# A change to a kernel

A Trainium2 kernel in raw Bass. Each change is traced through the code before it is run; then its result is given, and at the end why.

## The inputs

From the reference program:

~~~python
D_MODEL = 1024
BATCH = 1
SEQ = 512
DEPTH = 4
N_MIXERS = 3
N_HEADS = 16
HEAD_DIM = 64
Q_DIM = N_HEADS * HEAD_DIM
N_KV_HEADS = 4
GQA_GROUP = N_HEADS // N_KV_HEADS
WINDOW = 128
BLOCK = 128
GMLP_WIDTH = D_MODEL
GMLP_CHUNK = 128
GMLP_GROUPS = 8
GMLP_GROUP_DIM = GMLP_WIDTH // GMLP_GROUPS
KV_RANK = 128
IDX_HEADS = 8
IDX_DIM = 64
TOPK_MAX = 256
REL_BUCKETS = 32
REL_MAX_DIST = 128
D_FF = 2816
CONV_WIDTH = 3
EPS = 1e-6
SWA_IN = (N_HEADS + 2 * N_KV_HEADS) * HEAD_DIM
DSA_SPLITS = (Q_DIM, Q_DIM + KV_RANK, Q_DIM + KV_RANK + IDX_HEADS * IDX_DIM, Q_DIM + KV_RANK + IDX_HEADS * IDX_DIM + IDX_DIM)
DSA_IN = DSA_SPLITS[3] + IDX_HEADS
kernel_name = 'hybrid_swa_gmlp_dsa_convffn'
~~~

The reference program's inputs, by name, type and shape:

~~~text
x: float32 [1, 512, 1024]
rel_bias: float32 [32, 16]
l0_norm_pre_mix: float32 [1024]
l0_norm_post_mix: float32 [1024]
l0_attn_w_in: float32 [1024, 1536]
l0_attn_sinks: float32 [16]
l0_attn_w_out: float32 [1024, 1024]
l0_norm_pre_ffn: float32 [1024]
l0_norm_post_ffn: float32 [1024]
l0_ffn_w_up: float32 [1024, 5632]
l0_ffn_conv_w: float32 [3, 5632]
l0_ffn_conv_b: float32 [5632]
l0_ffn_w_down: float32 [2816, 1024]
l1_norm_pre_mix: float32 [1024]
l1_norm_post_mix: float32 [1024]
l1_gmlp_w_in: float32 [1024, 2048]
l1_gmlp_ln_g: float32 [1024]
l1_gmlp_ln_b: float32 [1024]
l1_gmlp_w_s: float32 [8, 128, 128]
l1_gmlp_b_s: float32 [8, 128]
l1_gmlp_w_out: float32 [1024, 1024]
l1_norm_pre_ffn: float32 [1024]
l1_norm_post_ffn: float32 [1024]
l1_ffn_w_up: float32 [1024, 5632]
l1_ffn_conv_w: float32 [3, 5632]
l1_ffn_conv_b: float32 [5632]
l1_ffn_w_down: float32 [2816, 1024]
l2_norm_pre_mix: float32 [1024]
l2_norm_post_mix: float32 [1024]
l2_dsa_w_in: float32 [1024, 1736]
l2_dsa_kv_norm: float32 [128]
l2_dsa_kidx_norm: float32 [64]
l2_dsa_w_uk: float32 [128, 16, 64]
l2_dsa_w_uv: float32 [128, 16, 64]
l2_dsa_w_out: float32 [1024, 1024]
l2_norm_pre_ffn: float32 [1024]
l2_norm_post_ffn: float32 [1024]
l2_ffn_w_up: float32 [1024, 5632]
l2_ffn_conv_w: float32 [3, 5632]
l2_ffn_conv_b: float32 [5632]
l2_ffn_w_down: float32 [2816, 1024]
l3_norm_pre_mix: float32 [1024]
l3_norm_post_mix: float32 [1024]
l3_attn_w_in: float32 [1024, 1536]
l3_attn_sinks: float32 [16]
l3_attn_w_out: float32 [1024, 1024]
l3_norm_pre_ffn: float32 [1024]
l3_norm_post_ffn: float32 [1024]
l3_ffn_w_up: float32 [1024, 5632]
l3_ffn_conv_w: float32 [3, 5632]
l3_ffn_conv_b: float32 [5632]
l3_ffn_w_down: float32 [2816, 1024]
~~~

## The kernel

This version passes the check below. Parts that the changes do not touch are left out, as marked.

~~~python
import math
from contextlib import ExitStack
import numpy as np
import concourse.bass as bass
from concourse import mybir
P = 128
D = 1024
SEQ = 512
DEPTH = 4
KT = D // P
TT = SEQ // P
HEADS = 16
HD = 64
KV_HEADS = 4
PAIRS = HEADS // 2
FF = 2816
FFT = FF // P
# ... lines 18 to 23 left out
EPS = 1e-6
RING = 4
RAW = 4
AHEAD = RING
KINDS = [i % 3 for i in range(DEPTH)]
# ... lines 29 to 34 stand in the diff
BASE = [sum(LAYER_SLABS[:i]) for i in range(DEPTH)]
DOWN = [b + n - DOWN_SLOTS for b, n in zip(BASE, LAYER_SLABS)]
SLABS = sum(LAYER_SLABS)
UNITS = PAIRS * TT
DOUBLES = UNITS // 2
# ... lines 40 to 56 left out
        tables.append(rows)
    return np.concatenate(tables, axis=1)
def build(nc, slabs, x_in, gains, conv, sinks, rel_bias, onehot, wsT, ln_g, ln_b, b_s, kv_g, kidx_g, out):
    f32, f32r, bf16 = mybir.dt.float32, mybir.dt.float32r, mybir.dt.bfloat16
    ALU = mybir.AluOpType
# ... lines 62 to 67 stand in the diff
            return ctx.enter_context(nc.sbuf_tensor(name, shape, dt))
        def sem(name):
            return ctx.enter_context(nc.semaphore(name))
# ... lines 71 to 77 stand in the diff
        act = sb("act", [P, 24, SEQ])
        act_r = nc.alloc_sbuf_tensor_at("act_r", [P, 24, SEQ], f32r, offset=act_at)
        a_hi = sb("a_hi", [P, 2, SEQ], f32r)
        a_lo = sb("a_lo", [P, 2, SEQ], f32r)
        vbuf = sb("vbuf", [P, TT, D])
        work_at = nc.sbuf_base
        work = sb("work", [P, 4, D])
        work_r = nc.alloc_sbuf_tensor_at("work_r", [P, 4, D], f32r, offset=work_at)
        bias_at = nc.sbuf_base
        bias = sb("bias", [P, HEADS, 2 * P])
        bias_r = nc.alloc_sbuf_tensor_at("bias_r", [P, HEADS, 2 * P], f32r, offset=bias_at)
        g_post_at = nc.sbuf_base
        g_post = sb("g_post", [P, D])
        g_post_r = nc.alloc_sbuf_tensor_at("g_post_r", [P, D], f32r, offset=g_post_at)
        g_pre_at = nc.sbuf_base
# ... lines 93 to 98 stand in the diff
        sink_sb = sb("sink_sb", [P, 2, HEADS])
        nsink = sb("nsink", [P, 2, HEADS])
        kv_gain = sb("kv_gain", [P, P])
        kidx_gain = sb("kidx_gain", [P, HD])
        rb_sb = sb("rb_sb", [BUCKETS, HEADS])
        ss = sb("ss", [P, 16])
# ... lines 105 to 116 left out
        ps = ctx.enter_context(nc.psum_tensor("ps", [P, 8, SEQ], f32))
        raw_in = [sem(f"raw_in{r}") for r in range(RAW)]
        hi_made = sem("hi_made")
        lo_made = sem("lo_made")
# ... lines 121 to 123 left out
        w_used = sem("w_used")
        x_loaded = [sem(f"x_loaded{t}") for t in range(TT)]
        consts_in = sem("consts_in")
# ... lines 127 to 147 left out
        xn_made = sem("xn_made")
        xn_T = sem("xn_T")
        h_hi_made = sem("h_hi_made")
        h_made = sem("h_made")
        tap2 = sem("tap2")
        tap1 = sem("tap1")
        tap0 = sem("tap0")
        silu_done = sem("silu_done")
        gated = sem("gated")
        a_hi_made = sem("a_hi_made")
        a_made = sem("a_made")
        s_made = sem("s_made")
# ... lines 160 to 165 stand in the diff
        op_lo = sem("op_lo")
        t1_hi = sem("t1_hi")
        t1_lo = sem("t1_lo")
        s1_hi = sem("s1_hi")
# ... lines 170 to 245 left out
        EXTRA = 3
        AFTER_POOL = {}
        for L in ATT:
            if KINDS[L] == 2:
                AFTER_POOL[BASE[L]] = BASE[L] + 20
        EARLY = 4
        SQUARES = TT + 2 * TT * (2 * DEPTH - 1) + TT - 1
        EARLY_TILES = {}
        for L, (b, kind) in enumerate(zip(BASE, KINDS)):
# ... lines 255 to 259 left out
        flat_bias = bias.rearrange("p h s -> p (h s)")
        flat_vbuf = vbuf.rearrange("p t d -> p (t d)")
        def early_raw(c):
            n = max(b for b in EARLY_TILES if b <= c)
            if n in BASE:
                return act[:, 8 + 2 * (c - n):10 + 2 * (c - n), :].rearrange("p a b -> p (a b)")
            return flat_bias[:, (c - n) * D:(c - n + 1) * D]
        def passed(c):
# ... lines 268 to 279 stand in the diff
            n = DOWN[L] - (DOWN_SLOTS - FFT) * L
            return n + 2 * (c - n - FFT - STEPS) + 1 if c >= n + FFT else c
        def summed(c):
            return any(n <= c < n + FFT for n in DOWN)
# ... lines 284 to 301 left out
        HALF = SEQ // 2
        def quarters(j):
            return [flat_act[:, 2 * SEQ * j + HALF * q:2 * SEQ * j + HALF * (q + 1)] for q in range(4)]
        def s1_place(j):
            return flat_bias[:, 3 * SEQ + HALF * j:3 * SEQ + HALF * (j + 1)] if j < STEPS - 1 else flat_act[:, 0:HALF]
        def pa_place(j):
            return flat_vbuf[:, SEQ * j:SEQ * (j + 1)] if j < 8 else flat_bias[:, SEQ * (j - 8):SEQ * (j - 7)]
# ... lines 309 to 325 left out
        def s1_parts(j):
            if j < S1_AHEAD:
                start = 3 * SEQ + HALF * j
                return work_r[:, 2 + j // 4, HALF * (j % 4):HALF * (j % 4 + 1)], \
                    bias_r.rearrange("p h s -> p (h s)")[:, start:start + HALF]
            q = j - S1_AHEAD
            return h_hi[:, q, 0:HALF], h_lo[:, q, 0:HALF]
        def pa_parts(j):
            r = j % PA_RING
# ... lines 335 to 340 stand in the diff
            return act[:, 17 + 2 * i, :]
        def u3_place(i):
            return act[:, 13 + 2 * i, :]
        def t1_slot(L, j):
            return DOWN[L] + FFT + j
# ... lines 346 to 394 left out
        def sw_scores_of(d):
            bank = 2 * (d % 2)
# ... lines 397 to 407 left out
        def _(sp):
# ... lines 409 to 422 left out
            def ring_slabs(first, end):
                loops = (end - first) // RAW
                with sp.Fori(0, loops) as i:
                    for r in range(RAW):
                        ring(first + r, i)
                for c in range(first + RAW * loops, end):
                    ring(c)
            def early_slabs(n):
                sets = passed(n) - 1
                if sets:
                    sp.wait_ge(early_lo, EARLY * sets)
                if n in BASE:
                    sp.wait_ge(t1_lo, STEPS * BASE.index(n))
                for j in range(EARLY):
                    sp.dma_start(early_raw(n + j), slabs[dram(n + j)]).then_inc(early_in[j], 16)
            for L, kind in enumerate(KINDS):
                n1 = BASE[L] + IN_SLABS[kind] + OUT_SLABS
# ... lines 440 to 444 left out
                else:
                    if L == 0:
                        ring_slabs(EARLY, EARLY + RAW)
                        sp.wait_ge(rows_out, 32)
                        sp.dma_start(bias[:, :, :], bias_dram[0]).then_inc(bias_in, 16)
                        ring_slabs(EARLY + RAW, EARLY + 2 * RAW)
                        sp.dma_start(conv_sb[:, :, :, :], conv).then_inc(consts_in, 16)
                        sp.dma_start(kv_gain[:, :], kv_g.partition_broadcast(P)).then_inc(consts_in, 16)
                        sp.dma_start(kidx_gain[:, :], kidx_g.partition_broadcast(P)).then_inc(consts_in, 16)
                    ring_slabs(BASE[L] + EARLY + (2 * RAW if L == 0 else 0), n1)
                    if kind == 0:
                        sp.wait_ge(sw_added, 2 * DOUBLES * (ATT[L] // 2 + 1))
# ... lines 457 to 463 stand in the diff
                    ring(second_slot(L, j))
            sp.wait_ge(x_new, TT * 2 * DEPTH + 1)
            sp.dma_start(out[0, toks(TT - 1), SEQ:D], x[:, TT - 1, SEQ:D]).then_inc(out_done, 16)
            sp.wait_ge(out_done, 16 * (TT + 1))
        @block.gpsimd
        def _(pool):
# ... lines 470 to 484 left out
            def swa_probs(L):
# ... lines 486 to 491 left out
                def part(d):
# ... lines 493 to 521 left out
            def at_probs(n):
                for d in range(DOUBLES):
                    pool.wait_ge(at_recip, d + 1)
                    for i, b in enumerate(at_tiles(d)):
                        j, probs = 2 * (d % 2) + i, at_scored(d, i)
                        pool.tensor_tensor(probs, probs, rden[:, j, :].unsqueeze(2).to_broadcast([P, 2, (b + 1) * P]),
                                           ALU.mult).then_inc(at_norm, 1)
                    if d in (5, 7):
                        split_lo(n + 16 + d // 2, n + 17 + d // 2)
            def split_lo(n, end):
                pool.wait_ge(lo_made, made(n) - 1)
                for c in range(n, end):
# ... lines 534 to 552 stand in the diff
                    pool.wait_ge(op_lo, STEPS * L + j + 1)
                    pool.dma_start(t1_place(j), even[:, 0:SEQ]).then_inc(t1_first, 16)
                    pool.wait_ge(t1_first, t1_count(L, j))
                    pool.dma_start(t1_place(j), even[:, SEQ:D], accum_op=ALU.add).then_inc(t1_in, 16)
            for L, kind in enumerate(KINDS):
                if kind == 1:
# ... lines 559 to 563 left out
                if kind == 2:
# ... lines 565 to 569 left out
                    split_lo(BASE[L] + 8, BASE[L] + 14)
                    mask_bias(ATT[L])
                    split_lo(BASE[L] + 14, BASE[L] + 18)
                if kind == 0:
# ... lines 574 to 580 stand in the diff
            squares = [0]
            def split_hi(c, i=0):
                if isinstance(i, int):
                    c, i = c + 4 * i, 0
                    if c >= SLABS:
                        return
                sc.wait_ge(raw_in[raw_slot(c)], 64 // RAW * i + raw_count(c))
                if made(c) > RING:
                    sc.wait_ge(w_used, 4 * i + (c - (RING + EARLY if early(c - RING) else RING) + 1))
                if isinstance(i, int) and summed(c):
                    L = max(k for k in range(DEPTH) if DOWN[k] <= c)
                    j, odd = divmod(c - DOWN[L], 2)
                    sc.wait_ge(t_made, t_count(L, j, 3 + odd))
                sc.activation(w_hi[:, c % RING, :], raw[:, raw_slot(c), :], ACT.Copy).then_inc(hi_made, 1)
            def split_early(c):
                n = max(b for b in EARLY_TILES if b <= c)
                sc.wait_ge(early_in[c - n], 16 * passed(n))
                sc.activation(weight(0, c), early_raw(c), ACT.Copy).then_inc(early_hi, 1)
# ... lines 599 to 616 left out
            def norm_steps(k, n):
                post = k > 0
                def root(places, source, column, done):
# ... lines 620 to 624 left out
                    sc.activation(rt[:, column:column + 1], ss[:, column:column + 1], ACT.Sqrt,
                                  bias=eps[:, 0:1], scale=1.0 / D).then_inc(done, 1)
# ... lines 627 to 843 left out
            def dsa_in(L):
# ... lines 845 to 880 left out
                def evac_q(m, used):
                    sc.wait_ge(w_used, used)
                    sc.activation(act[:, Q_AT + m, :], ps[:, 4 + m % 4, :], ACT.Copy, scale=HD ** -0.5).then_inc(q_ev, 1)
                    split_hi(used - 1 + AHEAD)
                evac_q(0, n + 7)
                for o in range(16):
# ... lines 887 to 891 left out
                    sc.activation(dst, ps[:, o % 4, :], ACT.Copy).then_inc(kvp_ev, 1)
# ... lines 893 to 896 left out
            def ffn_up(L, n0):
                def tap(c, i, e):
                    n = 4 * i + (n0 + 2 * c)
                    sc.wait_ge(w_used, n + e + 1)
                    if not e and not (isinstance(i, int) and i == 0):
                        sc.wait_ge(gated, 2 * i + (FFT * L + c - 1))
                    sc.wait_ge(consts_in, 16 * EXTRA)
# ... lines 904 to 909 stand in the diff
                def pair(c, i=0):
                    tap(c, i, 0)
                    tap(c, i, 1)
# ... lines 913 to 925 stand in the diff
                operand(L, 1)
                pair(1, end - 1)
                s1(L, 4)
                s1(L, 5)
                operand(L, 2)
                s1(L, 6)
# ... lines 932 to 943 left out
            def operand(L, j):
                if j < STEPS - 1:
                    sc.wait_ge(s_made, 5 * ((STEPS - 1) * L + j + 1))
# ... lines 947 to 953 left out
            def s1(L, j):
# ... lines 955 to 959 left out
            def ffn_down(L, k):
# ... lines 961 to 963 left out
                def t1(j):
                    slot = t1_slot(L, j)
# ... lines 966 to 973 left out
                def pa(j):
# ... lines 975 to 977 left out
                    hi, _ = pa_parts(j)
# ... lines 979 to 1060 left out
            for L, kind in enumerate(KINDS):
# ... lines 1062 to 1078 left out
                n1 = n0 + IN_SLABS[kind]
# ... lines 1080 to 1090 left out
        def _(ve):
            def split_lo(c, i=0):
                if isinstance(i, int):
                    c, i = c + 4 * i, 0
                    if c >= SLABS:
                        return
                if c in AFTER_POOL.values() and isinstance(i, int) and i == 0:
                    ve.wait_ge(lo_made, made(c) - 1)
                ve.wait_ge(hi_made, 4 * i + made(c))
                ve.tensor_tensor(w_lo[:, c % RING, :], raw[:, raw_slot(c), :], w_hi[:, c % RING, :].bitcast(f32),
                                 ALU.subtract).then_inc(lo_made, 1)
            def split_early(c):
                ve.wait_ge(early_hi, early_made(c))
                ve.tensor_tensor(weight(1, c), early_raw(c), weight(0, c).bitcast(f32),
                                 ALU.subtract).then_inc(early_lo, 1)
            def norm_steps(k):
                p0, q0 = TT * (k - 1), TT * k
                if k == 0:
                    ve.wait_ge(gains_in, 16)
                else:
                    ve.wait_ge(gains_in, 32 * k + (16 if k < 2 * DEPTH else 0))
                def y(t):
                    ve.wait_ge(post_rt, p0 + t + 1)
# ... lines 1114 to 1119 stand in the diff
                def add(t):
                    ve.wait_ge(post_y, p0 + t + 1)
                    ve.tensor_tensor(x[:, t, :], x[:, t, :], work[:, 0, :], ALU.add).then_inc(x_new, 1)
                def norm(t):
                    ve.wait_ge(pre_rt, q0 + t + 1)
# ... lines 1125 to 1128 left out
                    ve.scalar_tensor_tensor(work[:, 2 + t % 2, :], x[:, t, :], rinv[:, 4 + t:5 + t], g_pre[:, :],
                                            ALU.mult, ALU.mult).then_inc(xn_made, 1)
                def lo(t):
                    ve.wait_ge(h_hi_made, q0 + t + 1)
                    ve.tensor_tensor(h_lo[:, :, toks(t)], ps[:, 2 * t:2 * t + 2, :].rearrange(
                        "p a (k t) -> p (a k) t", t=P), h_hi[:, :, toks(t)].bitcast(f32), ALU.subtract).then_inc(h_made, 1)
                def last_tile():
                    t = TT - 1
                    ve.wait_ge(squared, SQUARES + 1)
                    ve.tensor_scalar(ms[:, t:t + 1], ss[:, t:t + 1], 1.0 / D, EPS, ALU.mult, ALU.add).then_inc(tail_ms, 1)
                    ve.wait_ge(x_new, p0 + t)
                    for half in range(2):
                        ve.wait_ge(squared, SQUARES + 1 + half)
                        cols = slice(half * SEQ, (half + 1) * SEQ)
                        ve.tensor_tensor(work[:, 0, cols], ps[:, 2 * t + half, :], g_post[:, cols], ALU.mult).then_inc(tail_z, 1)
# ... lines 1144 to 1146 left out
                    for half in range(2):
                        ve.wait_ge(tail_z, half + 1)
                        cols = slice(half * SEQ, (half + 1) * SEQ)
# ... lines 1150 to 1152 left out
            def norms(k, n):
                y, add, norm, lo, last_tile = norm_steps(k)
# ... lines 1155 to 1162 left out
            def down(n0, tiles, a0, first=False):
                def a_part(c, i=0):
                    hi, lo = input_places(c, tiles)
# ... lines 1166 to 1390 left out
            def dsa_in(L):
# ... lines 1392 to 1445 left out
                for b in reversed(range(1, TT)):
                    ve.wait_ge(top_rep, (rounds - 1) * (TT - 1) + b)
                    ve.tensor_scalar(mask[:, b - 1, 0:(b + 1) * P], act[:, SC_AT + b - 1, 0:(b + 1) * P],
                                     0.5 * (FUTURE + TAKEN), MASKED, ALU.is_gt, ALU.mult).then_inc(mask_made, 1)
            def ffn_up(L, n0):
                def taps(c, i):
                    par = c % 2
                    u0 = 4 * i + (UP_SLABS * L + 2 * c)
                    for tap, done, before, sh in ((1, tap1, tap2, 1), (0, tap0, tap1, 2)):
                        for e in range(2):
                            y = work[:, par, e * SEQ + sh:(e + 1) * SEQ]
                            t = 4 * i + (2 * c + e)
# ... lines 1458 to 1463 stand in the diff
                    ve.tensor_tensor(act[:, 2 * i + c, :], work[:, c % 2, 0:SEQ], work[:, c % 2, SEQ:D],
                                     ALU.mult).then_inc(gated, 1)
                def pair(c, i=0):
                    taps(c, i)
# ... lines 1468 to 1479 stand in the diff
                s1(L, 1)
                first_sum(L, 0)
                s1(L, 2)
                s1(L, 3)
                operand(L, 1)
# ... lines 1485 to 1509 left out
            def s1(L, j):
                hi, lo = s1_parts(j)
                ve.wait_ge(s1_hi, STEPS * L + j + 1)
                ve.tensor_tensor(lo, s1_place(j), hi.bitcast(f32), ALU.subtract).then_inc(s1_lo, 1)
            def operand(L, j):
                hi, lo = op_parts(j)
                ve.wait_ge(op_hi, STEPS * L + j + 1)
                ve.tensor_tensor(lo, act[:, 2 * j:2 * j + 2, :], hi.bitcast(f32), ALU.subtract).then_inc(op_lo, 1)
            def first_sum(L, j):
                even = DOWN[L] + 2 * j
                b11, b12 = raw[:, raw_slot(even), 0:SEQ], raw[:, raw_slot(even), SEQ:D]
# ... lines 1521 to 1524 left out
            def odd_sum(L, j):
                even, odd = DOWN[L] + 2 * j, DOWN[L] + 2 * j + 1
                b12, b22 = raw[:, raw_slot(even), SEQ:D], raw[:, raw_slot(odd), SEQ:D]
                ve.wait_ge(raw_in[raw_slot(odd)], raw_count(odd))
                ve.tensor_tensor(b22, b22, b12, ALU.subtract).then_inc(t_made, 1)
            def next_sum(L, j):
                even, odd = DOWN[L] + 2 * j, DOWN[L] + 2 * j + 1
                b11, b12 = raw[:, raw_slot(even), 0:SEQ], raw[:, raw_slot(even), SEQ:D]
# ... lines 1533 to 1535 left out
            def last_sum(L, j):
                even, odd = DOWN[L] + 2 * j, DOWN[L] + 2 * j + 1
                b21, t2 = raw[:, raw_slot(odd), 0:SEQ], raw[:, raw_slot(even), SEQ:D]
                ve.wait_ge(t_made, t_count(L, j, 3))
                ve.tensor_tensor(b21, b21, t2, ALU.add).then_inc(t_made, 1)
            def ffn_down(L, k):
                n0, n = DOWN[L], DOWN[L] + DOWN_SLOTS
                def t1(j):
                    slot = t1_slot(L, j)
# ... lines 1545 to 1551 left out
                def pa(j):
                    hi, lo = pa_parts(j)
# ... lines 1554 to 1566 left out
                def c12(i):
                    ve.wait_ge(m_done, (TT - 1) * (k - 1) + i + 1)
                    ve.tensor_tensor(ps[:, 5 + 2 * i, :], ps[:, 2 * i + 1, :], p1_place(i), ALU.subtract).then_inc(c12_made, 1)
                def c22(i):
                    ve.wait_ge(c21_made, 2 * L + i + 1)
                    ve.wait_ge(c12_made, 2 * L + i + 1)
                    ve.tensor_tensor(ps[:, 2 * i + 1, :], ps[:, 2 * i + 1, :], d_place(i), ALU.subtract).then_inc(c22_made, 1)
# ... lines 1574 to 1683 left out
        def _(pe):
            def forward(c, i, bank, part=range(KT), cols=slice(0, SEQ)):
                s = c % RING
                if part[0] == 0:
                    pe.wait_ge(lo_made, 4 * i + made(c))
                for k in part:
                    hi, lo = w_hi[:, s, k * P:(k + 1) * P], w_lo[:, s, k * P:(k + 1) * P]
                    pe.matmul(ps[:, bank, cols], hi, h_hi[:, k, cols], start=k == 0, stop=False)
                    pe.matmul(ps[:, bank, cols], hi, h_lo[:, k, cols], start=False, stop=False)
                    last = pe.matmul(ps[:, bank, cols], lo, h_hi[:, k, cols], start=False, stop=k == KT - 1)
                if part[-1] == KT - 1:
                    last.then_inc(w_used, 1)
# ... lines 1696 to 2078 left out
            def dsa_in(L):
# ... lines 2080 to 2108 left out
                for o in range(16):
                    slab, m = n + 7 + o // 8, o % 8
                    s = slab % RING
                    if m == 0:
                        pe.wait_ge(lo_made, made(slab))
# ... lines 2114 to 2116 left out
                    if o < 8:
                        cols = slice(m * P, (m + 1) * P)
                        parts = [(w_hi[:, s, cols], a_hi[:, 0, :]), (w_hi[:, s, cols], a_lo[:, 0, :]),
                                 (w_lo[:, s, cols], a_hi[:, 0, :])]
                    else:
                        cols = slice((m % 2) * SEQ, (m % 2 + 1) * SEQ)
# ... lines 2123 to 2127 left out
                for m in range(1, PAIRS - 1):
# ... lines 2129 to 2131 left out
                        pe.wait_ge(q_ev, PAIRS * a + m - 3)
                    forward(n + 8 + m, 0, 4 + m % 4)
            def ffn_up(L, n0):
                def pair(c, i=0):
                    par = c % 2
# ... lines 2137 to 2145 stand in the diff
                def product(bank, parts, at, slot, cols, begin, end, onto=False):
                    hi, lo = parts
                    s = slot % RING
                    pe.matmul(ps[:, bank, :], hi[at], w_hi[:, s, cols], start=begin, stop=False, skip_group_check=onto)
                    pe.matmul(ps[:, bank, :], hi[at], w_lo[:, s, cols], start=False, stop=False, skip_group_check=onto)
                    return pe.matmul(ps[:, bank, :], lo[at], w_hi[:, s, cols], start=False, stop=end, skip_group_check=onto)
# ... lines 2152 to 2203 left out
                for i in range(2):
                    p1(j, i).then_inc(p1_done, 1)
                    done = p6(j, i)
# ... lines 2207 to 2295 left out
    def forward(w):
        n = w.shape[1] // P
        return list(w.reshape(KT, P, n, P).transpose(2, 1, 0, 3).reshape(n, P, D))
# ... lines 2299 to 2301 left out
    slabs = []
    for L, kind in enumerate(KINDS):
# ... lines 2304 to 2324 left out
    for L in range(DEPTH):
        gains += [get[f"l{L}_{n}"] for n in ("norm_pre_mix", "norm_post_mix", "norm_pre_ffn", "norm_post_ffn")]
    conv = []
    for L in range(DEPTH):
# ... lines 2329 to 2347 left out
~~~

## The check

Each version is built for the chip and then run in the instruction-level simulator with its race detector on. The run must end, and the outputs must be finite and agree with the reference within bounds. A version can fail by a data race, a semaphore race, a deadlock, NaN or inf, wrong values, a read of memory that it has not written, or a refusal by the build. The simulator fills memory that was never written with NaN and refuses most reads of bytes that still belong to an earlier tile.

## Change 1, to the kernel above

~~~diff
--- before.py
+++ after.py
@@ -29,6 +29,9 @@
 IN_SLABS = {0: 12, 1: 16, 2: 16}
 OUT_SLABS = D // P
 UP_SLABS = 2 * FFT
+FAST, FAST_END = 4, 18
+FASTS = (FAST_END - FAST) // 2
+PARTS = "a11", "x1", "x2", "x3", "x4"
 STEPS = FFT // 2
 DOWN_SLOTS = FFT + 2 * STEPS
 LAYER_SLABS = [IN_SLABS[k] + OUT_SLABS + UP_SLABS + DOWN_SLOTS for k in KINDS]
@@ -62,6 +65,7 @@
     ACT = mybir.ActivationFunctionType
     AX = mybir.AxisListType
     bias_dram = [nc.dram_tensor(f"bias_dram{t}", [P, HEADS, 2 * P], f32, kind="Internal").ap() for t in range(2)]
+    x_dram = nc.dram_tensor("x_dram", [TT, P, D], f32, kind="Internal").ap()
     bias_rows = nc.dram_tensor("bias_rows", [HEADS, 2 * REV], f32, kind="Internal").ap()
     with ExitStack() as ctx:
         def sb(name, shape, dt=f32):
@@ -71,7 +75,9 @@
         raw = sb("raw", [P, RAW, D])
         w_hi = sb("w_hi", [P, RING, D], f32r)
         w_lo = sb("w_lo", [P, RING, D], f32r)
+        x_at = nc.sbuf_base
         x = sb("x", [P, TT, D])
+        x_r = nc.alloc_sbuf_tensor_at("x_r", [P, TT, D], f32r, offset=x_at)
         h_hi = sb("h_hi", [P, KT, SEQ], f32r)
         h_lo = sb("h_lo", [P, KT, SEQ], f32r)
         act_at = nc.sbuf_base
@@ -93,6 +99,7 @@
         g_pre = sb("g_pre", [P, D])
         g_pre_r = nc.alloc_sbuf_tensor_at("g_pre_r", [P, D], f32r, offset=g_pre_at)
         conv_sb = sb("conv_sb", [P, DEPTH, UP_SLABS, 4])
+        conv_neg = sb("conv_neg", [P, DEPTH, FASTS, 3])
         ident = sb("ident", [P, P])
         ident16 = sb("ident16", [P, P], bf16)
         same_tile = sb("same_tile", [P, P])
@@ -160,6 +167,21 @@
         s_last = sem("s_last")
         kept_last = sem("kept_last")
         t_made = sem("t_made")
+        neg_made = sem("neg_made")
+        x_out = sem("x_out")
+        x_back = sem("x_back")
+        in_sum = sem("in_sum")
+        in_hi = sem("in_hi")
+        in_lo = sem("in_lo")
+        x1_in = sem("x1_in")
+        x3_in = sem("x3_in")
+        x4_in = sem("x4_in")
+        part_hi_made = {name: sem(f"{name}_hi") for name in PARTS}
+        part_lo_made = {name: sem(f"{name}_lo") for name in PARTS}
+        up_x2 = sem("up_x2")
+        up_mm = sem("up_mm")
+        up_copy = sem("up_copy")
+        up_c = sem("up_c")
         t1_first = sem("t1_first")
         t1_in = sem("t1_in")
         op_hi = sem("op_hi")
@@ -268,12 +290,14 @@
             return sum(n <= c for n in EARLY_TILES)
         def early(c):
             return any(0 <= c - n < EARLY for n in EARLY_TILES)
+        def loaded(c):
+            return c + 1 - EARLY * passed(c) - STEPS * sum(n + FFT + STEPS <= c for n in DOWN)
         def made(c):
-            return c + 1 - EARLY * passed(c) - STEPS * sum(n + FFT + STEPS <= c for n in DOWN)
+            return loaded(c) - sum(up_slab(L, q, e) <= c for L in range(DEPTH) for q in range(FAST, FAST_END, 2) for e in range(2))
         def raw_slot(c):
-            return (made(c) - 1) % RAW
+            return (loaded(c) - 1) % RAW
         def raw_count(c):
-            return 16 * ((made(c) - 1) // RAW + 1)
+            return 16 * ((loaded(c) - 1) // RAW + 1)
         def dram(c):
             L = max(i for i in range(DEPTH) if BASE[i] <= c)
             c -= (DOWN_SLOTS - FFT) * L
@@ -335,6 +359,41 @@
             if r < 4:
                 return h_hi[:, 2 * r:2 * r + 2, HALF:SEQ], h_lo[:, 2 * r:2 * r + 2, HALF:SEQ]
             return (part[:, r - 4, :].rearrange("p (a b) -> p a b", a=2) for part in (a_hi, a_lo))
+        def fast(L, q):
+            return FASTS * L + (q - FAST) // 2
+        def up_slab(L, q, e=0):
+            return BASE[L] + IN_SLABS[KINDS[L]] + OUT_SLABS + 2 * q + e
+        def up_bank(q, e):
+            return (0 if q // 2 % 2 else 4) + e
+        def sum_place():
+            return act[:, 19, :]
+        def kept_sum(n):
+            return flat_bias[:, 2 * SEQ + HALF * n:2 * SEQ + HALF * (n + 1)] if n < 2 else act[:, 18, 0:HALF]
+        def part_source(L, q, name):
+            row2, row1 = raw_slot(up_slab(L, q)), raw_slot(up_slab(L, q, 1))
+            return {"a11": raw[:, row1, :], "x1": raw[:, row2, :], "x2": sum_place(),
+                    "x3": raw[:, row1, 0:SEQ], "x4": raw[:, row1, SEQ:D]}[name]
+        def part_places(L, q, name):
+            if name in ("x2", "x3"):
+                return a_hi[:, ("x2", "x3").index(name), :], a_lo[:, ("x2", "x3").index(name), :]
+            slot = up_slab(L, q, name == "a11") % RING
+            cols = slice(0, SEQ) if name == "x4" else slice(0, D)
+            return w_hi[:, slot, cols], w_lo[:, slot, cols]
+        def up_parts(L, q, name):
+            if name in ("x2", "x3", "x4"):
+                return part_places(L, q, name)
+            row, half = {"a11": ("a11", 0), "a12": ("a11", 1), "x1": ("x1", 0), "a22": ("x1", 1)}[name]
+            return tuple(part[:, SEQ * half:SEQ * (half + 1)] for part in part_places(L, q, row))
+        def h_quarter(ks, ts):
+            return tuple(part[:, KT // 2 * ks:KT // 2 * (ks + 1), HALF * ts:HALF * (ts + 1)] for part in (h_hi, h_lo))
+        def in_parts(n):
+            pair = ((g_post_r[:, :], g_pre_r[:, :]), (x_r[:, 0, :], x_r[:, 1, :]),
+                    (work_r[:, 2, :], work_r[:, 3, :]), (x_r[:, 2, :], x_r[:, 3, :]))[n]
+            return tuple(part.rearrange("p (k t) -> p k t", t=HALF) for part in pair)
+        def whole(ks, ts):
+            return vbuf.rearrange("p t d -> p (t d)").rearrange("p (k t) -> p k t", t=SEQ)[
+                :, KT // 2 * ks:KT // 2 * (ks + 1), HALF * ts:HALF * (ts + 1)]
+        IN_PLACES = (0, 0), (0, 1), (1, 1), (1, 0)
         def p1_place(i):
             return act[:, 5 + 2 * i, :]
         def d_place(i):
@@ -457,7 +516,25 @@
                     else:
                         sp.wait_ge(at_added, 2 * DOUBLES)
                     early_slabs(n1)
-                ring_slabs(n1 + EARLY, DOWN[L] + FFT)
+                ring_slabs(n1 + EARLY, up_slab(L, FAST))
+                for q in range(FAST, FAST_END + 2, 2):
+                    for e in range(2):
+                        c = up_slab(L, q, e)
+                        if q == FAST:
+                            sp.wait_ge(lo_made, made(c - RAW))
+                        elif e:
+                            sp.wait_ge(part_lo_made["x3"], fast(L, q - 2) + 1)
+                            sp.wait_ge(part_lo_made["x4"], fast(L, q - 2) + 1)
+                        else:
+                            sp.wait_ge(part_lo_made["x1"], fast(L, q - 2) + 1)
+                            sp.wait_ge(up_x2, fast(L, q - 2) + 1)
+                        sp.dma_start(raw[:, raw_slot(c), :], slabs[dram(c)]).then_inc(raw_in[raw_slot(c)], 16)
+                    if q < FAST_END:
+                        for e in range(2):
+                            c = up_slab(L, q + 1, e)
+                            sp.wait_ge(lo_made, made(c - RAW))
+                            sp.dma_start(raw[:, raw_slot(c), :], slabs[dram(c)]).then_inc(raw_in[raw_slot(c)], 16)
+                ring_slabs(up_slab(L, FAST_END + 1), DOWN[L] + FFT)
                 for j in range(STEPS):
                     if j == RAW and L + 1 < DEPTH:
                         early_slabs(n2)
@@ -534,19 +611,40 @@
                     pool.wait_ge(hi_made, made(c))
                     pool.tensor_tensor(w_lo[:, c % RING, :], raw[:, raw_slot(c), :], w_hi[:, c % RING, :].bitcast(f32),
                                        ALU.subtract).then_inc(lo_made, 1)
-            def down_sums(L):
-                for j in range(STEPS - 1):
-                    a21, a11, a22, a12 = quarters(j)
-                    s1, kept, s4 = s1_place(j), pa_place(j)[:, 0:HALF], pa_place(j)[:, HALF:SEQ]
-                    done = 5 * ((STEPS - 1) * L + j)
-                    pool.wait_ge(gated, FFT * L + 2 * j + 2)
-                    pool.tensor_tensor(s1, a21, a22, ALU.add).then_inc(s_made, 1)
-                    pool.tensor_copy(kept, a12).then_inc(s_made, 1)
-                    pool.tensor_tensor(a21, a11, a21, ALU.subtract).then_inc(s_made, 1)
-                    pool.wait_ge(s_made, done + 2)
-                    pool.tensor_tensor(a12, s1, a11, ALU.subtract).then_inc(s_made, 1)
-                    pool.wait_ge(s_made, done + 4)
-                    pool.tensor_tensor(s4, kept, a12, ALU.subtract).then_inc(s_made, 1)
+            def down_sums(L, j):
+                a21, a11, a22, a12 = quarters(j)
+                s1, kept, s4 = s1_place(j), pa_place(j)[:, 0:HALF], pa_place(j)[:, HALF:SEQ]
+                done = 5 * ((STEPS - 1) * L + j)
+                pool.wait_ge(gated, FFT * L + 2 * j + 2)
+                if j == 0:
+                    pool.wait_ge(in_lo, 4 * (L + 1))
+                pool.tensor_tensor(s1, a21, a22, ALU.add).then_inc(s_made, 1)
+                pool.tensor_copy(kept, a12).then_inc(s_made, 1)
+                pool.tensor_tensor(a21, a11, a21, ALU.subtract).then_inc(s_made, 1)
+                pool.wait_ge(s_made, done + 2)
+                pool.tensor_tensor(a12, s1, a11, ALU.subtract).then_inc(s_made, 1)
+                pool.wait_ge(s_made, done + 4)
+                pool.tensor_tensor(s4, kept, a12, ALU.subtract).then_inc(s_made, 1)
+            def up_sums(L):
+                def x1(q):
+                    even = up_slab(L, q)
+                    slot = raw_slot(even)
+                    pool.wait_ge(raw_in[slot], raw_count(even))
+                    pool.dma_start(raw[:, slot, 0:SEQ], slabs[dram(even)][:, SEQ:D], accum_op=ALU.add).then_inc(x1_in, 16)
+                def x3_x4(q):
+                    row1 = raw_slot(up_slab(L, q, 1))
+                    pool.wait_ge(part_lo_made["a11"], fast(L, q) + 1)
+                    pool.wait_ge(up_x2, fast(L, q) + 1)
+                    pool.dma_start(raw[:, row1, 0:SEQ], slabs[dram(up_slab(L, q))][:, 0:SEQ], accum_op=ALU.add).then_inc(x3_in, 16)
+                    pool.dma_start(raw[:, row1, SEQ:D], sum_place(), accum_op=ALU.add).then_inc(x4_in, 16)
+                x1(FAST)
+                for q in range(FAST, FAST_END, 2):
+                    x3_x4(q)
+                    if q + 2 < FAST_END:
+                        x1(q + 2)
+                    down_sums(L, (q - FAST) // 2)
+                for j in range(FASTS, STEPS - 1):
+                    down_sums(L, j)
             def first_sums(L):
                 for j in range(T1_DMA, STEPS):
                     even = slabs[dram(DOWN[L] + 2 * j)]
@@ -574,7 +672,7 @@
                     swa_probs(L)
                 elif kind == 2:
                     at_probs(BASE[L])
-                down_sums(L)
+                up_sums(L)
                 first_sums(L)
         @block.scalar
         def _(sc):
@@ -904,6 +1002,80 @@
                     t = 4 * i + (2 * c + e)
                     sc.activation(work[:, c % 2, e * SEQ:(e + 1) * SEQ], ps[:, 2 * (c % 2) + e, :], ACT.Identity,
                                   bias=conv_sb[:, L, t, 3:4], scale=conv_sb[:, L, t, 2:3]).then_inc(tap2, 1)
+                def fast_tap(q, e):
+                    sc.wait_ge(up_c, 3 * fast(L, q) + 2 + e)
+                    if not e:
+                        sc.wait_ge(up_mm, 5 * fast(L, q) + 4)
+                        sc.wait_ge(gated, FFT * L + q - 1)
+                    sc.wait_ge(neg_made, 1)
+                    scale = conv_sb[:, L, 2 * q + 1, 2:3] if e else conv_neg[:, L, (q - FAST) // 2, 2:3]
+                    sc.activation(work[:, q % 2, e * SEQ:(e + 1) * SEQ], ps[:, up_bank(q, e), :], ACT.Identity,
+                                  bias=conv_sb[:, L, 2 * q + e, 3:4], scale=scale).then_inc(tap2, 1)
+                def copy(q, n):
+                    if n == 2:
+                        sc.wait_ge(w_used, up_slab(L, q) + 2)
+                    else:
+                        sc.wait_ge(up_mm, 5 * fast(L, q) + (1, 3)[n])
+                    if q > FAST:
+                        sc.wait_ge(up_c, 3 * fast(L, q - 2) + (1, 3, 2)[n])
+                    sc.activation(kept_sum(n), ps[:, up_bank(q, 0), 0:HALF], ACT.Copy).then_inc(up_copy, 1)
+                def part_hi(q, name):
+                    even, odd = up_slab(L, q), up_slab(L, q, 1)
+                    if name == "a11":
+                        sc.wait_ge(raw_in[raw_slot(odd)], raw_count(odd))
+                        if q > FAST:
+                            sc.wait_ge(up_mm, 5 * fast(L, q - 2) + 2)
+                        else:
+                            sc.wait_ge(w_used, up_slab(L, q - 2) + 2)
+                    elif name == "x1":
+                        sc.wait_ge(x1_in, 16 * (fast(L, q) + 1))
+                        if q > FAST:
+                            sc.wait_ge(up_mm, 5 * fast(L, q - 2) + 5)
+                        else:
+                            sc.wait_ge(w_used, up_slab(L, q - 2) + 1)
+                    elif name == "x2":
+                        sc.wait_ge(up_x2, fast(L, q) + 1)
+                        if q > FAST:
+                            sc.wait_ge(up_mm, 5 * fast(L, q - 2) + 3)
+                        else:
+                            sc.wait_ge(w_used, up_slab(L, q - 2) + 1)
+                    elif name == "x3":
+                        sc.wait_ge(x3_in, 16 * (fast(L, q) + 1))
+                        sc.wait_ge(w_used, up_slab(L, q - 2) + 2)
+                    else:
+                        sc.wait_ge(x4_in, 16 * (fast(L, q) + 1))
+                        sc.wait_ge(w_used, even + 1)
+                    sc.activation(part_places(L, q, name)[0], part_source(L, q, name), ACT.Copy)                      .then_inc(part_hi_made[name], 1)
+                def in_high(n):
+                    sc.wait_ge(in_sum, 8 * L + 5 + n)
+                    sc.wait_ge(x_out, 16 * TT * (L + 1))
+                    hi, _ = in_parts(n)
+                    sc.activation(hi, whole(*IN_PLACES[n]), ACT.Copy).then_inc(in_hi, 1)
+                def period(q):
+                    i = q // 2
+                    tap(1, i - 1, 1)
+                    split_hi(up_slab(L, q + 1))
+                    silu(1, i - 1)
+                    copy(q, 0)
+                    part_hi(q, "x3")
+                    split_hi(up_slab(L, q + 1, 1))
+                    copy(q, 1)
+                    part_hi(q, "x4")
+                    copy(q, 2)
+                    if q + 2 < FAST_END:
+                        part_hi(q + 2, "a11")
+                        part_hi(q + 2, "x2")
+                        fast_tap(q, 0)
+                        part_hi(q + 2, "x1")
+                        fast_tap(q, 1)
+                    else:
+                        fast_tap(q, 0)
+                        sc.wait_ge(up_mm, 5 * fast(L, q) + 5)
+                        split_hi(up_slab(L, q + 2))
+                        fast_tap(q, 1)
+                        split_hi(up_slab(L, q + 2, 1))
+                    silu(0, i)
+                    tap(1, i, 0)
                 def silu(c, i):
                     sc.wait_ge(tap0, 4 * i + (UP_SLABS * L + 2 * c + 1))
                     sc.activation(work[:, c % 2, 0:SEQ], work[:, c % 2, 0:SEQ], ACT.Silu).then_inc(silu_done, 1)
@@ -913,13 +1085,31 @@
                     split_hi(n0 + 2 * c + AHEAD, i)
                     silu(c, i)
                     split_hi(n0 + 2 * c + 1 + AHEAD, i)
+                for t in range(TT):
+                    sc.wait_ge(xn_made, TT * (2 * L + 1) + t + 1)
+                    sc.dma_start(x_dram[t], x[:, t, :]).then_inc(x_out, 16)
                 end = FFT // 2 - 1
-                for c in range(2):
-                    pair(c)
-                with sc.Fori(1, end - 1) as i:
-                    for c in range(2):
-                        pair(c, i)
+                pair(0)
+                pair(1)
+                for n in range(4):
+                    in_high(n)
+                tap(0, 1, 0)
+                part_hi(FAST, "x1")
+                tap(0, 1, 1)
+                part_hi(FAST, "a11")
+                silu(0, 1)
+                part_hi(FAST, "x2")
+                tap(1, 1, 0)
+                for q in range(FAST, FAST_END, 2):
+                    period(q)
+                tap(1, end - 2, 1)
+                split_hi(up_slab(L, FAST_END + 1))
+                silu(1, end - 2)
+                split_hi(up_slab(L, FAST_END + 1, 1))
                 pair(0, end - 1)
+                sc.wait_ge(w_used, up_slab(L, FAST_END))
+                for t in range(TT):
+                    sc.dma_start(x[:, t, :], x_dram[t]).then_inc(x_back, 16)
                 operand(L, 0)
                 for j in range(4):
                     s1(L, j)
@@ -1114,6 +1304,8 @@
                     ve.reciprocal(rinv[:, t:t + 1], rt[:, t:t + 1]).then_inc(post_r, 1)
                     if t > 0:
                         ve.wait_ge(x_new, p0 + t)
+                    elif k > 0 and k % 2 == 0:
+                        ve.wait_ge(x_back, 8 * TT * k)
                     ve.wait_ge(post_r, p0 + t + 1)
                     ve.scalar_tensor_tensor(two(work[:, 0, :]), ps[:, 2 * t:2 * t + 2, :], rinv[:, t:t + 1],
                                             two(g_post[:, :]), ALU.mult, ALU.mult).then_inc(post_y, 1)
@@ -1458,6 +1650,85 @@
                             ve.wait_ge(before, u0 + e + 1)
                             ve.scalar_tensor_tensor(y, ps[:, 2 * par + e, 0:SEQ - sh], conv_sb[:, L, t, tap:tap + 1], y,
                                                     ALU.mult, ALU.add).then_inc(done, 1)
+                def slab_taps(q, e):
+                    u = UP_SLABS * L + 2 * q + e + 1
+                    inside = FAST <= q < FAST_END and q % 2 == 0
+                    bank = up_bank(q, e) if inside else 2 * (q % 2) + e
+                    for tap, done, earlier, sh in ((1, tap1, tap2, 1), (0, tap0, tap1, 2)):
+                        y = work[:, q % 2, e * SEQ + sh:(e + 1) * SEQ]
+                        t = 2 * q + (1 if inside else e)
+                        scale = conv_neg[:, L, (q - FAST) // 2, tap:tap + 1] if inside and not e else conv_sb[:, L, t, tap:tap + 1]
+                        ve.wait_ge(earlier, u)
+                        ve.scalar_tensor_tensor(y, ps[:, bank, 0:SEQ - sh], scale, y, ALU.mult, ALU.add).then_inc(done, 1)
+                def c11(q):
+                    o = ps[:, up_bank(q, 1), 0:HALF]
+                    ve.wait_ge(w_used, up_slab(L, q) + 1)
+                    ve.wait_ge(up_copy, 3 * fast(L, q) + 1)
+                    ve.tensor_tensor(o, o, kept_sum(0), ALU.add).then_inc(up_c, 1)
+                def c22(q):
+                    ve.wait_ge(up_copy, 3 * fast(L, q) + 3)
+                    ve.tensor_tensor(ps[:, up_bank(q, 0), HALF:SEQ], ps[:, up_bank(q, 1), HALF:SEQ], kept_sum(2), ALU.add)                      .then_inc(up_c, 1)
+                def c12(q):
+                    o = ps[:, up_bank(q, 1), HALF:SEQ]
+                    ve.wait_ge(up_mm, 5 * fast(L, q) + 5)
+                    ve.tensor_tensor(o, o, kept_sum(1), ALU.add).then_inc(up_c, 1)
+                def part_lo(q, name):
+                    hi, lo = part_places(L, q, name)
+                    ve.wait_ge(part_hi_made[name], fast(L, q) + 1)
+                    ve.tensor_tensor(lo, part_source(L, q, name), hi.bitcast(f32), ALU.subtract).then_inc(part_lo_made[name], 1)
+                def x2(q):
+                    row2, row1 = raw_slot(up_slab(L, q)), raw_slot(up_slab(L, q, 1))
+                    ve.wait_ge(x1_in, 16 * (fast(L, q) + 1))
+                    ve.wait_ge(raw_in[row1], raw_count(up_slab(L, q, 1)))
+                    if q > FAST:
+                        ve.wait_ge(part_lo_made["x2"], fast(L, q))
+                    ve.tensor_tensor(sum_place(), raw[:, row2, 0:SEQ], raw[:, row1, 0:SEQ], ALU.add).then_inc(up_x2, 1)
+                def join(n):
+                    place = IN_PLACES[n]
+                    hi, lo = h_quarter(*place)
+                    ve.wait_ge(h_made, TT * (2 * L + 2))
+                    ve.tensor_tensor(whole(*place), hi.bitcast(f32), lo.bitcast(f32), ALU.add).then_inc(in_sum, 1)
+                def differ(n):
+                    b11, b12, b22, b21 = (whole(*place) for place in IN_PLACES)
+                    ve.wait_ge(in_sum, 8 * L + 4 + n)
+                    if n == 0:
+                        ve.tensor_tensor(b11, b11, b12, ALU.subtract).then_inc(in_sum, 1)
+                    elif n == 1:
+                        ve.tensor_tensor(b12, b22, b12, ALU.subtract).then_inc(in_sum, 1)
+                    elif n == 2:
+                        ve.scalar_tensor_tensor(b22, b11, -1.0, b22, ALU.mult, ALU.subtract).then_inc(in_sum, 1)
+                    else:
+                        ve.scalar_tensor_tensor(b21, b22, -1.0, b21, ALU.mult, ALU.subtract).then_inc(in_sum, 1)
+                def in_low(n):
+                    hi, lo = in_parts(n)
+                    ve.wait_ge(in_hi, 4 * L + n + 1)
+                    ve.tensor_tensor(lo, whole(*IN_PLACES[n]), hi.bitcast(f32), ALU.subtract).then_inc(in_lo, 1)
+                def period(q):
+                    i = q // 2
+                    slab_taps(q - 1, 1)
+                    split_lo(up_slab(L, q + 1))
+                    gate(1, i - 1)
+                    part_lo(q, "x3")
+                    split_lo(up_slab(L, q + 1, 1))
+                    c11(q)
+                    part_lo(q, "x4")
+                    c22(q)
+                    if q + 2 < FAST_END:
+                        x2(q + 2)
+                        part_lo(q + 2, "a11")
+                        part_lo(q + 2, "x2")
+                        slab_taps(q, 0)
+                        c12(q)
+                        part_lo(q + 2, "x1")
+                        slab_taps(q, 1)
+                    else:
+                        slab_taps(q, 0)
+                        c12(q)
+                        split_lo(up_slab(L, q + 2))
+                        slab_taps(q, 1)
+                        split_lo(up_slab(L, q + 2, 1))
+                    gate(0, i)
+                    slab_taps(q + 1, 0)
                 def gate(c, i):
                     ve.wait_ge(silu_done, 2 * i + (FFT * L + c + 1))
                     ve.wait_ge(tap0, 4 * i + (UP_SLABS * L + 2 * c + 2))
@@ -1468,12 +1739,36 @@
                     split_lo(n0 + 2 * c + AHEAD, i)
                     gate(c, i)
                     split_lo(n0 + 2 * c + 1 + AHEAD, i)
+                if L == 0:
+                    ve.wait_ge(consts_in, 16 * EXTRA)
+                    ve.tensor_scalar(conv_neg[:, :, :, :], conv_sb.rearrange("p l (q e) f -> p l q e f", e=2)[
+                        :, :, FAST:FAST_END:2, 0, 0:3], -1.0, None, ALU.mult).then_inc(neg_made, 1)
                 end = FFT // 2 - 1
-                for c in range(2):
-                    pair(c)
-                with ve.Fori(1, end - 1) as i:
-                    for c in range(2):
-                        pair(c, i)
+                for n in range(4):
+                    join(n)
+                pair(0)
+                differ(0)
+                differ(1)
+                pair(1)
+                differ(2)
+                differ(3)
+                in_low(0)
+                in_low(1)
+                in_low(2)
+                x2(FAST)
+                taps(0, 1)
+                part_lo(FAST, "x1")
+                gate(0, 1)
+                part_lo(FAST, "a11")
+                in_low(3)
+                part_lo(FAST, "x2")
+                slab_taps(FAST - 1, 0)
+                for q in range(FAST, FAST_END, 2):
+                    period(q)
+                slab_taps(FAST_END - 1, 1)
+                split_lo(up_slab(L, FAST_END + 1))
+                gate(1, end - 2)
+                split_lo(up_slab(L, FAST_END + 1, 1))
                 pair(0, end - 1)
                 operand(L, 0)
                 s1(L, 0)
@@ -2137,9 +2432,42 @@
                     pe.wait_ge(tap0, 4 * i + (UP_SLABS * L + 2 * c - 2))
                     forward(n0 + 2 * c, i, 2 * par)
                     forward(n0 + 2 * c + 1, i, 2 * par + 1)
-                with pe.Fori(1, FFT // 2) as i:
-                    for c in range(2):
-                        pair(c, i)
+                def product(q, e, half, name, operand, begin, onto=False):
+                    o = ps[:, up_bank(q, e), HALF * half:HALF * (half + 1)]
+                    (hi, lo), (b_hi, b_lo) = up_parts(L, q, name), operand
+                    for k in range(KT // 2):
+                        w = slice(k * P, (k + 1) * P)
+                        pe.matmul(o, hi[:, w], b_hi[:, k, :], start=begin and k == 0, stop=False, skip_group_check=onto)
+                        pe.matmul(o, hi[:, w], b_lo[:, k, :], start=False, stop=False, skip_group_check=onto)
+                        last = pe.matmul(o, lo[:, w], b_hi[:, k, :], start=False, stop=k == KT // 2 - 1, skip_group_check=onto)
+                    return last
+                for c in range(2):
+                    pair(c, 1)
+                for q in range(FAST, FAST_END, 2):
+                    even, f = up_slab(L, q), fast(L, q)
+                    if q >= FAST + 4:
+                        pe.wait_ge(tap0, UP_SLABS * L + 2 * (q - 4) + 2)
+                    pe.wait_ge(part_lo_made["a11"], f + 1)
+                    product(q, 0, 0, "a11", h_quarter(0, 0), True).then_inc(up_mm, 1)
+                    product(q, 1, 0, "a12", h_quarter(1, 0), True).then_inc(up_mm, 1)
+                    pe.wait_ge(up_copy, 3 * f + 1)
+                    pe.wait_ge(part_lo_made["x2"], f + 1)
+                    pe.wait_ge(in_lo, 4 * L + 4)
+                    product(q, 0, 0, "x2", in_parts(2), False, True).then_inc(up_mm, 1)
+                    pe.wait_ge(part_lo_made["x1"], f + 1)
+                    product(q, 1, 1, "x1", in_parts(0), True).then_inc(w_used, 1)
+                    pe.wait_ge(up_copy, 3 * f + 2)
+                    pe.wait_ge(part_lo_made["x3"], f + 1)
+                    product(q, 0, 0, "x3", in_parts(1), False, True).then_inc(w_used, 1)
+                    pe.wait_ge(tap0, UP_SLABS * L + 2 * q)
+                    forward(even + 2, 0, 2)
+                    pe.wait_ge(up_c, 3 * f + 2)
+                    product(q, 0, 0, "a22", in_parts(3), False, True).then_inc(up_mm, 1)
+                    pe.wait_ge(part_lo_made["x4"], f + 1)
+                    product(q, 1, 1, "x4", h_quarter(1, 1), False, True).then_inc(up_mm, 1)
+                    forward(even + 3, 0, 3)
+                for c in range(FAST_END, FFT):
+                    pair(c % 2, c // 2)
             def ffn_down(L, k):
                 n0 = DOWN[L]
                 low, high = slice(0, SEQ), slice(SEQ, D)
~~~

### Trace

1. The diff in order.
   - Constants FAST=4, FAST_END=18, FASTS=7.
   - DRAM `x_dram`, alias `x_r`, `conv_neg` (4·7·3·4 = 336 B per partition), 23 semaphores.
   - `loaded` is separated from `made`; raw slots follow `loaded`.
   - Place helpers put sums and parts in `act` rows 18 and 19, `bias`, `a_hi`/`a_lo`, `g_post`/`g_pre`, `x`, `work` rows 2 and 3, and `vbuf`.
   - SP loads fast slabs under part semaphores. Pool runs `up_sums` with accumulating DMAs and interleaves `down_sums`.
   - ScalarE, VectorE and PE replace their loops with periods for q = 4, 6, ..., 16. `x` is spilled and restored.

2. Counts. Fast slabs are left out of `made`, since they no longer go through `split_hi`/`split_lo`. For c = up_slab(19,0), `made(c) - made(c-4)` is 4, because q=18 is not in `range(4, 18, 2)`. PE raises `w_used` four times per period (x1, x3, two forwards), so it stays at slab index + 1. The last ring range is 6 up slabs + 22 down slabs = 28, seven whole loops. The body of `ring` is left out.

3. Does a raw row get reloaded too soon? The even row for q waits for `part_lo_made["x1"]` and `up_x2` of q-2. Its readers are x2 and the x1 hi and lo, and lo waits for hi. The odd row waits for x3 and x4 lo. For q=4 the wait is `made(c - RAW)`, slab q=2, an ordinary slab. Slabs of q+1 wait for `lo_made` of q-1. Closed.

4. Accumulating DMAs. The Trainium skill's DMA page says the accumulate reads and later writes its destination with nothing holding the bytes. x1 waits for `raw_in`. x3 and x4 wait for `part_lo_made["a11"]` and `up_x2`, so every reader of the odd row is through; they write disjoint halves. Could x2(q+2) overwrite `sum_place()` while the x4 DMA reads it? VectorE runs `part_lo(q, "x4")` first, whose hi waits for `x4_in`. Each x semaphore's next DMA depends on consumers of the previous one, so a wait is not met by a mixed count.

5. Weight slots. x4 overwrites columns 0:SEQ of the even slot after `w_used >= even + 1`, when x1's product is done; a22 remains in SEQ:D. x1 of q+2 waits for `up_mm` 5f+5, after both a22 and x4. a11 waits for 5f+2, after a12. For q=16 the split of up_slab(18) waits for 5f+5 explicitly. x2 uses 5f+3, and x3 uses `up_slab(L, q - 2) + 2`, the previous x3 product. All match PE order.

6. PSUM, q=4: banks 4 and 5.
   - a11 writes bank 4 low; a12 writes bank 5 low while copy 0 reads bank 4.
   - x2 adds to bank 4 after copy 0.
   - x1 starts bank 5 high. Its start clears the bank's bits but not the low data, and PE adds nothing more to low.
   - c11 touches bank 5 only after `w_used` shows x1 done.
   - x3 adds to bank 4 after copy 1.
   - c22 writes bank 4 high after copy 2, and PE's a22 waits for `up_c` 3f+2.
   - x4 adds to bank 5 high, where x1 left the bits set; c12 waits for 5f+5.
   - `fast_tap(q, 0)` waits for 5f+4, `fast_tap(q, 1)` for c12.
   - Bank reuse: q=6 takes banks 0 and 1, last used by q=2. PE already waited for `tap0` = 8 (per layer) in period 4, which covers q≤3. q=8 waits for 10, which covers q=4. q=18 waits for 34, which covers q≤16.

7. Algebra. Let row 1 be the odd slab and row 2 the negated even slab. Then S1=-x1, S2=-x2, S3=x3, S4=a12+x2=x4. `differ` leaves -T1, T3, -T2 and T4 in places 0 to 3. Products x2·(-T2) and x1·(-T1) have both signs cancelled; a22·T4 is added because A22 is negated. C11, C12, C21 and C22 land in banks b+1 and b as the taps read them. The even output is negated, and `conv_neg` holds -1 times taps 0:3 of even slabs; the bias stays positive. Values hold.

8. Spill of `x`. The stores wait for `xn_made`; `in_high` waits for `x_out` at 64(L+1) before any write to `x_r`. The restore waits for `w_used >= up_slab(L, 18)`, reached by the q=17 odd forward, after the last in_parts read; the skill's TensorE page says matmuls complete in program order. The post norm at even k waits for 8·4·k = 64(L+1), matching 4 DMAs of 16 per layer, before tile 0; later tiles follow on that queue. Does layer L+1's store race the old restore? `xn_made` follows that wait.

9. Borrowed places. `vbuf` is filled by `join` after `h_made`, and `down_sums` j=0 waits for `in_lo` 4(L+1) before overwriting it. `kept_sum` 0 and 1 occupy bias columns 1024 to 1536, below `s1_place` at 1536 and above kept pa rows 8 and 9. Rows 18 and 19 of `act` are gated only after VectorE's q=16 work. `work` rows 2 and 3 go back to s1 after the `w_used` wait before the restore. The timing of the gains DMA into `g_post` and `g_pre` is left out, so no clash is shown.

10. Taps and gates. `tap2`, `tap1` and `tap0` stay in slab order on their engines: (q,0), (q,1), (q+1,0), then (q+1,1). `fast_tap` waits for `gated` q-1, the last user of that `work` row. `copy` n waits for `up_c` entries 1, 3 and 2, which are c11, c12 and c22, the readers of its place.

11. Deadlock for q=4. copy 0 needs a11; x2 needs copy 0; x3 hi needs the pool's DMA, which needs only a11 lo and x2. copy 2 needs x3; c22 needs copy 2; a22 needs c22 and the q+1 split, both queued earlier. sc's a11(6) needs SP's odd load, which needs x4 lo, placed before VectorE's x2(6). `in_low(2)` needs `differ(2)`, queued earlier. The pool's `down_sums` j waits for gated 2j+2 = q-2, already reached. At q=16 the else branches match on both engines. No cycle appears.

12. Operands. c11, c12 and c22 take one PSUM input each; the pool touches only SBUF and DRAM; f32 accumulation goes by the pool queue as the skill asks. `conv_neg` is written after `consts_in` 48, and readers are behind `neg_made`. The total of semaphores cannot be formed from the printed lines.

13. The riskiest new access is x4's DMA read of `sum_place()` against the next x2, closed by `part_lo(q, "x4")` before `x2(q + 2)`. No fault was found; the remaining risk lies in the unseen gains loading. The forecast is a pass.

Verdict before the run: it passes the check (chance of passing: 75 in 100).

### Result

The version deadlocked.

~~~text
DeadlockException: Deadlock detected!
simulate(): machine quiescent with 50 timeline(s) still parked — deadlock:
  core 0 I-1241: parked on SemWait { wait: SyncWait { sync_type: semaphore, id: 147, ant_name: Some("gated"), wait_mode: sem_ge_imm, wait_value: Some(20), wait_reg: None }, receive_overhead_ns: 35 }
  core 0 I-13521: parked on SemWait { wait: SyncWait { sync_type: semaphore, id: 105, ant_name: Some("lo_made"), wait_mode: sem_ge_imm, wait_value: Some(53), wait_reg: None }, receive_overhead_ns: 29 }
[cut]
~~~

## Trying a fix

The message, cut after two entries, shows waits for `gated` 20 and `lo_made` 53. The first fits layer 0's Pool `down_sums` at j=9, the second PE's `pair` for q=18. `forward` waits for `4 * i + made(c)`, but `pair(c % 2, c // 2)` passes i=9 with base slab 20. That needs made(20)=17, likely since the filling of `EARLY_TILES` is left out; then 36+17=53, while slab 56 needs made(56)=39, the 14 fast slabs being excluded. Before q=18's taps VectorE has split only through slab 59, count 42. PE therefore starves the taps, `gated` stops at 18, and Pool starves too. The changed `made`, with the new calls past the fast range, set this off. The repair must evaluate `made` at the actual slab. Both `forward` calls of `pair` need it; `split_hi` and `split_lo` already fold integer i. Changing `forward` itself would touch left-out callers needlessly.

~~~diff
--- before.py
+++ after.py
@@ -2431,6 +2431,6 @@
                     par = c % 2
                     pe.wait_ge(tap0, 4 * i + (UP_SLABS * L + 2 * c - 2))
-                    forward(n0 + 2 * c, i, 2 * par)
-                    forward(n0 + 2 * c + 1, i, 2 * par + 1)
+                    forward(n0 + 2 * c + 4 * i, 0, 2 * par)
+                    forward(n0 + 2 * c + 1 + 4 * i, 0, 2 * par + 1)
                 def product(q, e, half, name, operand, begin, onto=False):
                     o = ps[:, up_bank(q, e), HALF * half:HALF * (half + 1)]
~~~

The weight slot is unchanged because four divides the added offset, and the slabs of q=18 to 21 now wait for their own `lo_made` counts. Every printed call of this `pair` passes an integer, so no register expression enters `made`. No semaphore or memory is added. The run now reaches the down projection and later layers for the first time, where the left-out `ring` body or the gains loads into borrowed places could expose a hidden race or count fault. Chance of passing: 66 in 100.

The patched version passed the check.

The pass confirms that PE's waits were the only fault this check meets, clearing the forecast's worry over `ring` and the gains loads for this check only; the patched version was not run on a chip. It cures the fault, adds no order and gives up no part of the change. For q=2 and 3 the waits keep their old values. That made(20) is 17 stays a guess at the left-out filling of `EARLY_TILES`.

## Why change 1 failed

The rule is the code's own semaphore arithmetic: `4 * i` added outside `made(c)` is right only if each trip between the base slab and the real one raises `lo_made` four times. Before the change each up slab that PE's loop reached did so, and that protected these lines. Whatever the base count is, the wait is 14 too high from q=18 on. A chip would hang too (not run): VectorE and Pool, whose splits raise `lo_made`, are themselves parked behind this wait.

The trace in hindsight. Step 2 treated the changed `made` at `up_slab(19,0)`: "`made(c) - made(c-4)` is 4". That difference holds, but it does not settle a user that extrapolates across the skipped slabs. No step evaluated the `lo_made` wait in PE's added `for c in range(FAST_END, FFT)`; step 6 took only its `tap0` wait, 34 for q=18. Step 11 ran q=4, glanced at q=16 and wrote "No cycle appears"; that is false, since PE's q=18 was not tried.

The printed code showed it: `forward` keeps `4 * i` outside `made(c)`, whereas the split functions of ScalarE and VectorE first do `c, i = c + 4 * i, 0` for an integer i. The `tap0` counts of steps 6 and 10 hold, because the taps still run for every slab.

To carry over. When a change makes some slabs skip a counting semaphore, check each wait that extrapolates as stride times trip from an earlier slab, and evaluate it for the first trip after the skipped range on every engine that waits.
